# A change to a kernel

A Trainium2 kernel in raw Bass. Each change is traced through the code before it is run; then its result is given, and at the end why.

## The inputs

From the reference program:

~~~python
D_MODEL = 1024
BATCH = 1
SEQ = 256
DEPTH = 2
DEC_BATCH = 1
DEC_SEQ = 32
PAST_LEN = 128
CHUNK = 64
Q_BLOCK = 128
HEAD_DIM = 64
ROPE_THETA = 10000.0
N_HEADS_A = 4
N_KV_A = 2
WINDOW_A = 128
N_HEADS_B = 4
N_IDX_HEADS = 4
IDX_DIM = 64
TOPK_MAX = 256
N_HEADS_C = 4
N_HEADS_D = 4
Q_LORA = 256
KV_LORA = 128
NOPE_DIM = 64
ROPE_DIM = 32
V_DIM_D = 64
D_MIX = (N_HEADS_A + N_HEADS_B + N_HEADS_C) * HEAD_DIM + N_HEADS_D * V_DIM_D
D_FF = 2816
DN_ALPHA = (2 * DEPTH) ** 0.25
DN_BETA = (8 * DEPTH) ** -0.25
LN_EPS = 1e-5
RMS_EPS = 1e-6
IN_SPLITS = (
    N_HEADS_A * HEAD_DIM, N_KV_A * HEAD_DIM, N_KV_A * HEAD_DIM,
    N_HEADS_B * HEAD_DIM, HEAD_DIM, HEAD_DIM,
    N_IDX_HEADS * IDX_DIM, IDX_DIM, N_IDX_HEADS,
    N_HEADS_C * HEAD_DIM, N_HEADS_C * HEAD_DIM, N_HEADS_C * HEAD_DIM,
    Q_LORA, KV_LORA, ROPE_DIM,
)
D_IN = sum(IN_SPLITS)
kernel_name = 'hybrid_streaming_encoder_step'
_drawn_inputs = setup_inputs
def setup_inputs(seed: int = 0) -> dict:
    key = jax.random.key(seed)
    ks = jax.random.split(key, 24)
    def nrm(k, shape, scale):
        return jax.random.normal(k, shape, jnp.float32) * scale
    win = min(WINDOW_A, PAST_LEN)
    return {
        'x_prompt': nrm(ks[0], (BATCH, SEQ, D_MODEL), 1.0),
        'x_sample': nrm(ks[1], (DEC_BATCH, DEC_SEQ, D_MODEL), 1.0),
        'cache_a_k': nrm(ks[2], (DEPTH, DEC_BATCH, win, N_KV_A, HEAD_DIM), 1.0),
        'cache_a_v': nrm(ks[3], (DEPTH, DEC_BATCH, win, N_KV_A, HEAD_DIM), 1.0),
        'cache_b_k': nrm(ks[4], (DEPTH, DEC_BATCH, PAST_LEN, HEAD_DIM), 1.0),
        'cache_b_v': nrm(ks[5], (DEPTH, DEC_BATCH, PAST_LEN, HEAD_DIM), 1.0),
        'cache_b_kidx': nrm(ks[6], (DEPTH, DEC_BATCH, PAST_LEN, IDX_DIM), 1.0),
        'cache_c_k': nrm(ks[7], (DEPTH, DEC_BATCH, PAST_LEN, N_HEADS_C, HEAD_DIM), 1.0),
        'cache_c_v': nrm(ks[8], (DEPTH, DEC_BATCH, PAST_LEN, N_HEADS_C, HEAD_DIM), 1.0),
        'cache_d_ckv': nrm(ks[9], (DEPTH, DEC_BATCH, PAST_LEN, KV_LORA), 1.0),
        'cache_d_krope': nrm(ks[10], (DEPTH, DEC_BATCH, PAST_LEN, ROPE_DIM), 1.0),
        'ln_g': 1.0 + nrm(ks[11], (DEPTH, 3, D_MODEL), 0.02),
        'ln_b': nrm(ks[12], (DEPTH, 3, D_MODEL), 0.02),
        'ffn_gate': nrm(ks[13], (DEPTH, 2, D_MODEL, D_FF), D_MODEL ** -0.5),
        'ffn_up': nrm(ks[14], (DEPTH, 2, D_MODEL, D_FF), D_MODEL ** -0.5),
        'ffn_down': nrm(ks[15], (DEPTH, 2, D_FF, D_MODEL), DN_BETA * D_FF ** -0.5),
        'w_in': nrm(ks[16], (DEPTH, D_MODEL, D_IN), D_MODEL ** -0.5),
        'attn_sinks': nrm(ks[17], (DEPTH, N_HEADS_A), 0.5),
        'g_cq': 1.0 + nrm(ks[18], (DEPTH, Q_LORA), 0.02),
        'g_ckv': 1.0 + nrm(ks[19], (DEPTH, KV_LORA), 0.02),
        'w_uq': nrm(ks[20], (DEPTH, Q_LORA, N_HEADS_D * (NOPE_DIM + ROPE_DIM)), Q_LORA ** -0.5),
        'w_ukv': nrm(ks[21], (DEPTH, KV_LORA, N_HEADS_D * (NOPE_DIM + V_DIM_D)), KV_LORA ** -0.5),
        'w_o': nrm(ks[22], (DEPTH, D_MIX, D_MODEL), DN_BETA * D_MIX ** -0.5),
    }
def setup_inputs(seed=0):
    import zlib
    import numpy as np
    out = dict(_drawn_inputs(seed))
    spreads = {}
    factors = {'cache_c_k': 4.801,
     'cache_d_krope': 3.36,
     'attn_sinks': 54.134,
     'g_cq': 8.0,
     'g_ckv': 2.867}
    for name, (base, spread) in spreads.items():
        noise = np.random.default_rng([zlib.crc32(name.encode()), seed]).standard_normal(out[name].shape)
        drawn = base * np.exp(spread * noise) if base else spread * noise
        out[name] = __import__('jax').numpy.asarray(drawn.astype(out[name].dtype))
    for name, factor in factors.items():
        out[name] = (out[name] * factor).astype(out[name].dtype)
    return out
~~~

## The kernel

This version passes the check below. Parts that the changes do not touch are left out, as marked.

~~~python
from contextlib import ExitStack
import concourse.bass as bass
from concourse import mybir
ALU = mybir.AluOpType
ACT = mybir.ActivationFunctionType
F32 = mybir.dt.float32
F32R = mybir.dt.float32r
BF16 = mybir.dt.bfloat16
AX_X = mybir.AxisListType.X
P = 128
DEPTH = 2
D_MODEL, D_FF = 1024, 2816
SEQ, DEC, PAST = 256, 32, 128
TOK = SEQ + DEC
KEYS = TOK + PAST
SKEYS = PAST + DEC
KD = D_MODEL // P
# ... lines 18 to 21 left out
V_TOK = 484
# ... lines 23 to 28 left out
GU_CHUNKS = KF
# ... lines 30 to 36 left out
WO_AT = MIX_AT + MIX_CHUNKS
FFN1_AT = WO_AT + WO_CHUNKS
LAYER_CHUNKS = FFN1_AT + FFN_CHUNKS
TM_AT = MIX_AT + 2
POOL_LOW = tuple(range(WO_AT, FFN1_AT + 1))
NRAW, NSPLIT = 3, 3
TURN, ALONE = 6, 4
KEEP_CLOCK = 8
# ... lines 45 to 50 stand in the diff
    return MIX_AT + i + (TM_CHUNKS if i >= 2 else 0)
def fm_chunk(local):
    return local - MIX_AT - (TM_CHUNKS if local >= TM_AT else 0)
def chunk_width(local):
    for at in (FFN0_AT, FFN1_AT):
        if at + GU_CHUNKS <= local < at + FFN_CHUNKS:
            return DOWN_SPLIT[(local - at - GU_CHUNKS) % 3] * 256
    if TM_AT <= local < TM_AT + TM_CHUNKS:
# ... lines 59 to 75 left out
WO_ROW = {"A": 0, "B": 1, "C": 2, "D": 3}
SWAP_AT = (0, 4, 0, 6)
D_SWAP = 1
TM_BANK = (2, 3, 6)
PV_BANK = (0, 4, 2, 0)
WO_PARTS = (("C", "A"), ("B", "D"))
SLOT = {"A": lambda h: h, "C": lambda h: h, "B": lambda h: 2 * (h % 2) + h // 2, "D": lambda h: 2 * (h % 2) + h // 2}
def tile_bank(t):
    return (0, 1, 4, 5)[t] if t < 4 else 7 - t % 2
def encoder_program(nc, weights, x_in, ln_gb, rms_g, sinks, k_cache, v_cache, tables, mats, masks, kr_tables,
                    out_y, out_k, out_ka, out_v, out_vs, out_va):
    ctx = ExitStack()
    with ctx:
        at = [16512]
        def sb(name, shape, dt=F32, offset=None):
            size = 2 if dt == BF16 else 4
            n = size
            for d in shape[1:]:
                n *= d
            n = (n + 31) // 32 * 32
            if offset is None:
                offset = at[0]
                at[0] += n
            return nc.alloc_sbuf_tensor_at(name, shape, dt, offset=offset), offset + n
        raw, _ = sb("raw", [P, NRAW, CH])
        w_high, _ = sb("w_high", [P, NSPLIT, CH], F32R)
        w_low, _ = sb("w_low", [P, NSPLIT, CH], F32R)
        hT, _ = sb("hT", [P, KD, TOK])
        x_high, _ = sb("x_high", [P, KD, TOK], F32R)
        x_low, _ = sb("x_low", [P, KD, TOK], F32R)
        z_at = at[0]
        z, _ = sb("z", [P, KD, TOK])
        rope_x, e = sb("rope_x", [P, 2, 2, TOK], offset=z_at)
# ... lines 109 to 115 stand in the diff
        rg, _ = sb("rg", [P, DEPTH, 3])
        snk, _ = sb("snk", [P, DEPTH, 9])
        eps, _ = sb("eps", [P, 1])
        c_z, _ = sb("c_z", [P, 4, 448], offset=at[0])
        oc_high, e = sb("oc_high", [P, 2, TOK], F32R, offset=at[0])
        oc_low, _ = sb("oc_low", [P, 2, TOK], F32R, offset=e)
        zsq, _ = sb("zsq", [P, 2, TOK])
        zsum, _ = sb("zsum", [P, 2, TOK])
        zsqsum, _ = sb("zsqsum", [P, 2, TOK])
        rstd, _ = sb("rstd", [P, TOK])
        msq, _ = sb("msq", [P, TOK])
        var, _ = sb("var", [P, TOK])
        qs, _ = sb("qs", [P, 2, P])
# ... lines 129 to 140 left out
        kn, e = sb("kn", [P, 2, KEYS], offset=e)
        qn, e = sb("qn", [P, 2, TOK], offset=e)
        qd_rot, e = sb("qd_rot", [P, TOK], offset=e)
        cq_x, e = sb("cq_x", [P, 2, TOK], offset=e)
# ... lines 145 to 153 left out
        probT, e = sb("probT", [P, 1792], offset=e)
# ... lines 155 to 161 left out
        recip, e = sb("recip", [P, 9], offset=e)
        ends.append(e)
# ... lines 164 to 169 stand in the diff
        kr_a, kr_b, kr_t = (rope_a[:, :, :].rearrange("p j t -> p (j t)")[:, 96 * i:96 * i + 96].rearrange(
            "p (b h n) -> p b h n", b=3, h=2) for i in range(3))
        m_blk0, m_a1, m_c1 = msk[:, 0:128], msk[:, 128:384], msk[:, 384:640]
        m_strict, id_bf = msk[:, 640:896], msk[:, 896:1024]
        rep_bf, _ = sb("rep_bf", [32, P], BF16, offset=max(ends))
        def sem(name):
            return ctx.enter_context(nc.semaphore(name))
# ... lines 177 to 180 left out
        raw_landed = [sem(f"raw_landed{i}") for i in range(NRAW)]
# ... lines 182 to 187 left out
        h_ready = sem("h_ready")
# ... lines 189 to 191 left out
        z_ready = sem("z_ready")
        zsq_ready = sem("zsq_ready")
        zsq_added = sem("zsq_added")
        zsum_ready, zsqsum_ready = sem("zsum_ready"), sem("zsqsum_ready")
        mean_ready, stat_ready = sem("mean_ready"), sem("stat_ready")
        zx_high_ready, zx_low_ready = sem("zx_high_ready"), sem("zx_low_ready")
        mean_copied = sem("mean_copied")
        early_read, early_scaled = sem("early_read"), sem("early_scaled")
        msq_ready, var_ready = sem("msq_ready"), sem("var_ready")
# ... lines 201 to 206 stand in the diff
        latent_squared, latent_summed = sem("latent_squared"), sem("latent_summed")
# ... lines 208 to 223 left out
        part_ready, part_added = sem("part_ready"), sem("part_added")
# ... lines 225 to 232 left out
            return (0, 6, 4)[t % 3]
# ... lines 234 to 240 stand in the diff
            return (n // 3 + (n % 3 == 2)) * LAYER_CHUNKS + (MIX_AT, FFN1_AT, FFN0_AT)[n % 3]
        def early_before(n):
            return EARLY.index(n)
        def by_pool(c):
            return c % LAYER_CHUNKS in POOL_LOW and c > 1
        def landed(c):
            return 16 * (c // NRAW + (c % NRAW > 0))
# ... lines 248 to 251 left out
        def c_parts(h):
            return c_z[:, h, 0:256], c_z[:, h, 256:384], c_z[:, h, 384:416], c_z[0:32, h, 416:448]
# ... lines 254 to 261 stand in the diff
        block = ctx.enter_context(nc.Block())
        @block.sync
        def _(sp):
            def load(l, local, m):
                c = l * LAYER_CHUNKS + local
                n = chunk_width(local)
                src = weights[l, local, :, 0:n] if isinstance(m, int) else \
# ... lines 269 to 274 stand in the diff
                sp.dma_start(hT[:, 2 * pair:2 * pair + 2, :], x_in[:, 2 * pair:2 * pair + 2, :]).then_inc(x_landed[pair], 16)
            for l in range(DEPTH):
                local = int(l == 0)
                while local < LAYER_CHUNKS:
                    if local in (FFN0_AT + ALONE, FFN1_AT + ALONE):
                        with sp.Fori(0, TURNS) as m:
                            for u in range(TURN):
                                load(l, local + u, m)
# ... lines 283 to 286 left out
            for pair in range(4):
                sp.wait_ge(h_ready, KD * (3 * DEPTH - 1) + 2 * pair + 2)
                sp.dma_start(out_y[:, 2 * pair:2 * pair + 2, :], hT[:, 2 * pair:2 * pair + 2, :]).then_inc(y_stored, 16)
            sp.wait_ge(y_stored, 4 * 16)
        @block.gpsimd
        def _(pool):
# ... lines 293 to 298 left out
            def link(ins):
                links[0] += 1
                ins.then_inc(pool_link, 1)
                pool.wait_ge(pool_link, links[0])
# ... lines 303 to 312 stand in the diff
                pool.tensor_tensor(zsqsum[:, 0, :], zsqsum[:, 0, :], zsq[:, 0, :], ALU.add).then_inc(zsqsum_ready, 1)
            def low(l, local):
                c = l * LAYER_CHUNKS + local
                r, wh, wl = chunk(local)
                pool.wait_ge(low_ready, c)
                pool.wait_ge(high_ready, c + 1)
                for i in range(4):
                    n = slice(512 * i, 512 * i + 512)
                    ins = pool.tensor_tensor(wl[:, n], r[:, n], wh[:, n].bitcast(F32), ALU.subtract)
# ... lines 322 to 351 left out
        def _(pe):
            links = [0]
            def link(mm):
                links[0] += 1
                mm.then_inc(pe_link, 1)
                pe.wait_ge(pe_link, links[0])
# ... lines 358 to 361 left out
            def ffn(l, i):
                f, base = 2 * l + i, (FFN0_AT, FFN1_AT)[i]
                event = 3 * l + (0, 2)[i]
                def gate_up(t, k, m=0):
                    _, wh, wl = (a.rearrange("p (g k n) -> p g k n", g=2, k=KD) for a in chunk(base + t))
# ... lines 367 to 380 left out
                def first_two(k):
                    pe.wait_ge(x_high_ready, KD * event + k + 1)
                    both = []
                    for t in (1, 2):
                        _, wh, wl = (a.rearrange("p (g k n) -> p g k n", g=2, k=KD) for a in chunk(base + t))
# ... lines 386 to 392 left out
                    pe.wait_ge(x_low_ready, KD * event + k + 1)
# ... lines 394 to 405 left out
                else:
                    for k in range(KD):
                        first_two(k)
                    pe.wait_ge(early_read, early_before(event - 1) + 1)
# ... lines 410 to 416 left out
                for q in range(4):
                    if q > 1:
                        pe.wait_ge(z_ready, 5 * event + q - 1)
                    tile = 0
                    for third, n in enumerate(DOWN_SPLIT):
                        local = base + GU_CHUNKS + 3 * q + third
                        _, wh, wl = (a.rearrange("p (f n) -> p f n", f=n) for a in chunk(local))
                        pe.wait_ge(low_ready, l * LAYER_CHUNKS + local + 1)
# ... lines 425 to 427 left out
                        for j, d in order:
                            if q == 0 and d == 0:
                                pe.wait_ge(hid_low_ready, f * KF + tile + j + 1)
                            mm = three(ps[:, down_bank(q) + d, 0:TOK], wh[:, j, d * P:(d + 1) * P],
                                       wl[:, j, d * P:(d + 1) * P], hid_high[:, tile + j, :], hid_low[:, tile + j, :],
                                       tile + j == 0, tile + j == KF - 1)
                            if q == 3 and third == 2 and d == 0 and j == n - 1:
# ... lines 435 to 472 stand in the diff
                        pe.matmul(ps[:, 5, :], id_bf, bcast(m_blk0, 4), start=True, stop=True)
            def early_tile(n, k):
                c = next_chunks(n)
# ... lines 476 to 481 stand in the diff
                               k == 0, k == KD - 1)
                if k == KD - 1:
                    mm.then_inc(chunk_used, 1)
# ... lines 485 to 526 left out
            def masked(parts):
                for out, m in parts:
                    first = [P, 2] + list(m.shape[1:])
# ... lines 530 to 557 left out
            def scores_d():
# ... lines 559 to 584 left out
                for pairs, last in ((nope, False), (turned, True)):
                    for lo, hi, keys in ((256, 384, slice(TOK, KEYS)), (384, 416, slice(SEQ, TOK))):
                        for (i, g), (q, k) in zip(slots, pairs):
                            rows = 32 * (2 * g + i)
# ... lines 589 to 611 left out
            def values(name, h):
                if name == "D":
                    c = slice(64 * h, 64 * h + 64)
                    return v_d[:, 0, c], v_d[:, 1, c], v_d[:, 3, c], v_d[0:32, 2, c]
                c = {"A": V_A + 64 * (h // 2), "B": V_B, "C": V_C + 64 * h}[name]
                c = slice(c, c + 64)
                return v_tok[:, 0, c], v_tok[:, 1, c], v_past[:, c], v_tok[0:32, 2, c]
            def weighted(l, run):
# ... lines 620 to 627 left out
                outs = [ps[64 * (h % 2):64 * (h % 2) + 64, PV_BANK[run] + h // 2, :] for h in range(4)]
                slot = [SLOT[name](h) for h in range(4)]
                for h, o in enumerate(outs):
                    v0, v1, _, _ = values(name, h)
                    if name == "C":
                        a0, a1, _, _ = c_parts(h)
                        pe.matmul(o[:, 0:256], v0, a0, start=True, stop=False, skip_group_check=True)
                        pe.matmul(o[:, 128:256], v1, a1, start=False, stop=True, skip_group_check=True)
                    else:
                        p0, p10, p11 = (probT[:, 512 * b + 128 * slot[h]:512 * b + 128 * slot[h] + 128] for b in range(3))
                        pe.matmul(o[:, 0:128], v0, p0, start=True, stop=True, skip_group_check=True)
                        pe.matmul(o[:, 128:256], v0, p10, start=True, stop=False, skip_group_check=True)
# ... lines 640 to 654 stand in the diff
                        for g in range(2) for i in range(2)]
            def window(bank):
# ... lines 657 to 667 left out
            def out_projection(l, local, side, bank, rows, tiles=(0, 1)):
                _, wh, wl = (a.rearrange("p (k n) -> p k n", k=4) for a in chunk(local))
                pe.wait_ge(low_ready, l * LAYER_CHUNKS + local + 1)
                names = WO_PARTS[(local - WO_AT) // 2]
                pe.wait_ge(o_low_ready, 4 * l + RUN.index(names[rows[-1] // 2]) + 1)
# ... lines 673 to 678 left out
            def c_scores(l):
# ... lines 680 to 684 left out
                for h in range(4):
                    first = ps[:, 2 + h, :].rearrange("p (i c k) -> p i c k", i=2, c=2)[:, :, 0, :]
# ... lines 687 to 690 left out
                for i in range(2):
                    for lo, hi, keys, toks in ((0, 256, slice(0, 128), slice(0, 256)), (256, 384, slice(128, 256), slice(128, 256)),
                                               (384, 416, slice(TOK, KEYS), slice(SEQ, TOK)),
                                               (416, 448, slice(SEQ, TOK), slice(SEQ, TOK))):
                        rows = keys.stop - keys.start
# ... lines 696 to 709 left out
            def mixer(l):
                event = 3 * l + 1
                def weights_of(i):
                    return (a.rearrange("p (j k n) -> p j k n", j=len(FM_TILES[i]), k=KD) for a in chunk(fm_local(i))[1:])
                def first_four(k):
                    pe.wait_ge(x_high_ready, KD * event + k + 1)
                    both = []
                    for i in range(2):
                        wh, wl = weights_of(i)
                        if k == 0:
                            pe.wait_ge(low_ready, l * LAYER_CHUNKS + fm_local(i) + 1)
                        for j, t in enumerate(FM_TILES[i]):
                            out = ps[:, tile_bank(t), 0:TOK]
                            pe.matmul(out, wh[:, j, k, :], x_high[:, k, :], start=(k == 0), stop=False, skip_group_check=True)
                            pe.matmul(out, wl[:, j, k, :], x_high[:, k, :], start=False, stop=False, skip_group_check=True)
                            both.append((out, wh[:, j, k, :], j))
                    pe.wait_ge(x_low_ready, KD * event + k + 1)
                    for out, wh, j in both:
# ... lines 728 to 745 stand in the diff
                    for j, t in enumerate(FM_TILES[i]):
# ... lines 747 to 750 left out
                        for k in range(KD):
                            mm = three(ps[:, tile_bank(t), 0:TOK], wh[:, j, k, :], wl[:, j, k, :], x_high[:, k, :],
                                       x_low[:, k, :], k == 0, k == KD - 1)
                        mm.then_inc(chunk_used if t == FM_TILES[i][-1] else half_ready, 1)
                        after_tile(t)
                def after_tile(t):
# ... lines 757 to 778 left out
                    if t == 14:
                        pe.wait_ge(o_low_ready, 4 * l + 1)
                        pe.wait_ge(latent_squared, 2 * (l + 1))
                        pe.matmul(ps[:, 1, 0:TOK], ones, ckv_sq, start=True, stop=True).then_inc(latent_summed, 1)
                for k in range(KD):
                    first_four(k)
                for k in range(KD):
                    token_major(k)
                    if k == 1:
# ... lines 788 to 793 stand in the diff
                    project(i)
                local = WO_AT - 1
                _, wh, wl = chunk(local)
                uqh, uql = (a[:, 0:768].rearrange("p (k n) -> p k n", k=2) for a in (wh, wl))
                ukh, ukl = (a[:, 768:1280] for a in (wh, wl))
# ... lines 799 to 803 left out
                def d_values(bank):
                    for half in range(2):
                        lo, rows = ((0, 128), (128, 128), (256, 32), (288, 128))[2 * (bank - 4) + half]
# ... lines 807 to 813 left out
                pe.wait_ge(low_ready, l * LAYER_CHUNKS + local + 1)
# ... lines 815 to 854 left out
                pe.wait_ge(part_added, 4 * l + 4)
# ... lines 856 to 870 stand in the diff
            def link(ins):
                links[0] += 1
                ins.then_inc(act_link, 1)
                act.wait_ge(act_link, links[0])
# ... lines 875 to 879 left out
            def high_part(c, m=0):
                r, wh, _ = chunk(c % LAYER_CHUNKS)
                act.wait_ge(raw_landed[c % NRAW], 16 * TURN // NRAW * m + landed(c))
                if c >= NSPLIT:
                    act.wait_ge(chunk_used, TURN * m + (c - NSPLIT + 1))
                act.activation(wh, r, ACT.Copy).then_inc(high_ready, 1)
            def ffn(l, i):
                f, base = 2 * l + i, l * LAYER_CHUNKS + (FFN0_AT, FFN1_AT)[i]
                def high(t, m=0):
                    act.wait_ge(gated_ready, TURN * m + (f * KF + t + 1))
                    act.activation(hidden(hid_high, t, m), gated[:, t % 2, :], ACT.Copy).then_inc(hid_high_ready, 1)
# ... lines 891 to 926 left out
            def square(n, q):
                act.wait_ge(z_ready, 5 * n + q + 1)
                if q == 0:
                    act.activation(zsqsum[:, :, :], z[:, 0:2, :], ACT.Square).then_inc(zsq_ready, 1)
                    if n in EARLY:
                        act.activation(zx_high[:, :, TOK:ZW].rearrange("p k c -> p c k"), gb[:, n // 3, n % 3, :, :], ACT.Copy)
# ... lines 933 to 949 stand in the diff
                l, which = n // 3, n % 3
                act.wait_ge(mean_ready, n + 1)
                act.activation(msq[:, :], stat_banks(n)[0], ACT.Square, scale=1.0 / D_MODEL).then_inc(msq_ready, 1)
                if n in EARLY:
                    act.activation(minus_mean[:, :], stat_banks(n)[0], ACT.Copy, scale=-1.0 / D_MODEL).then_inc(mean_copied, 1)
# ... lines 955 to 966 left out
                for j in range(KD):
                    act.wait_ge(norm_ready, KD * n + j + 1)
                    act.activation(hT[:, j, :], z[:, j, :], ACT.Identity,
                                   bias=gb[:, l, which, 1, j:j + 1]).then_inc(h_ready, 1)
# ... lines 971 to 987 left out
            def copy_t(l, s):
                for g in ((0, 1, 2) if s == 0 else (0, 2)):
# ... lines 990 to 992 left out
                    act.activation(probT[:, 512 * g:512 * g + 512], ps[:, T_BANK[s][g], :], ACT.Copy).then_inc(t_copied_act, 1)
            def out_high(l, run):
                act.wait_ge(weighted_ready, 4 * l + run + 1)
                act.activation(o_halves(RUN[run])[0], ps[:, PV_BANK[run]:PV_BANK[run] + 2, 0:TOK],
                               ACT.Copy).then_inc(o_high_ready, 1)
            def mixer(l):
# ... lines 999 to 1005 left out
                def copy(dst, t, scale=1.0):
                    finished(t)
                    act.activation(dst, ps[:, tile_bank(t), 0:TOK], ACT.Copy, scale=scale).then_inc(proj_copied, 1)
# ... lines 1009 to 1022 left out
                act.wait_ge(h_ready, KD * (3 * l + 1))
                to_rope(0, 0)
                to_rope(0, 1)
                to_rope(1, 0)
# ... lines 1027 to 1036 stand in the diff
                act.wait_ge(logits_ready, 3 * l + 2)
                act.activation(relu_0, ps[:, 0:2, 0:256], ACT.Relu)
# ... lines 1039 to 1046 left out
                act.activation(kT[:, KR, 0:TOK], ps[:, 3, 0:TOK], ACT.Copy).then_inc(kr_copied, 1)
# ... lines 1048 to 1067 left out
                act.activation(cq_high[:, :, :], cq_x[:, :, :], ACT.Copy).then_inc(latent_high_ready, 1)
# ... lines 1069 to 1078 left out
                act.activation(ckv_high[:, :], kT[:, CKV, :], ACT.Copy).then_inc(latent_high_ready, 1)
                act.wait_ge(d_projected, 4 * l + 1)
                act.activation(qn[:, :, :], ps[:, 0:2, 0:TOK], ACT.Copy).then_inc(d_copied, 1)
# ... lines 1082 to 1084 left out
                act.activation(rope_x[:, 0, 0, :], ps[:, 0, 0:TOK], ACT.Copy).then_inc(d_copied, 1)
# ... lines 1086 to 1089 left out
                act.activation(kn[:, :, :], ps[:, 6:8, 0:KEYS], ACT.Copy).then_inc(d_copied, 1)
# ... lines 1091 to 1094 left out
                act.activation(v_d[:, 3, :], ps[:, 5, 256:512], ACT.Copy).then_inc(d_copied, 1)
# ... lines 1096 to 1108 left out
            for pair in range(4):
                act.wait_ge(first_landed[pair], 16)
                act.activation(first_part(w_high[:, 0, :], pair), first_part(raw[:, 0, :], pair),
                               ACT.Copy).then_inc(first_high if pair < 3 else high_ready, 1)
                act.wait_ge(x_landed[pair], 16)
                for j in (2 * pair, 2 * pair + 1):
                    act.activation(x_high[:, j, :], hT[:, j, :], ACT.Copy).then_inc(x_high_ready, 1)
# ... lines 1116 to 1123 left out
        def _(dve):
            links = [0]
            def link(ins):
                links[0] += 1
                ins.then_inc(dve_link, 1)
                dve.wait_ge(dve_link, links[0])
# ... lines 1130 to 1140 left out
            def low_part(c, m=0):
                r, wh, wl = chunk(c % LAYER_CHUNKS)
                dve.wait_ge(high_ready, TURN * m + (c + 1))
                dve.tensor_tensor(wl, r, wh.bitcast(F32), ALU.subtract).then_inc(low_ready, 1)
            def low_half(c, half):
# ... lines 1146 to 1148 left out
                r, wh, wl = (a.rearrange("p (h n) -> p h n", h=2)[:, half, :] for a in chunk(c % LAYER_CHUNKS))
# ... lines 1150 to 1153 left out
                ins = dve.tensor_tensor(wl, r, wh.bitcast(F32), ALU.subtract)
# ... lines 1155 to 1157 left out
            def ffn(l, i):
# ... lines 1159 to 1176 left out
                def early_gate():
# ... lines 1178 to 1180 left out
                    for g, out in ((0, silu_g[:, 0, :]), (1, gated[:, 0, :])):
                        ins = dve.scalar_tensor_tensor(out=out, in0=minus_mean[:, :], scalar=shift[:, g, 0:1],
# ... lines 1183 to 1191 left out
                    dve.scalar_tensor_tensor(out=gated[:, 0, :], in0=gated[:, 0, :], scalar=shift[:, 1, 1:2],
                                             in1=silu_g[:, 0, :], op0=ALU.add, op1=ALU.mult).then_inc(gated_ready, 1)
# ... lines 1194 to 1210 left out
            def residual(n, q, used, after):
# ... lines 1212 to 1215 left out
                for tiles in ((2 * q, 2),) if q < 3 else ((6, 1), (7, 1)):
                    at_, count = tiles
# ... lines 1218 to 1221 left out
                    zt, out = z[:, at_:at_ + count, :], ps[:, bank + at_ % 2:bank + at_ % 2 + count, 0:TOK]
                    if n % 3 == 1:
                        dve.tensor_tensor(zt, zt, out, ALU.add).then_inc(z_ready, 1)
                    else:
# ... lines 1226 to 1234 stand in the diff
                        early_low(n, 2)
                    early_low(n, 3)
                    low_half(after, 1)
                    return
                if q == 0:
# ... lines 1240 to 1251 stand in the diff
                if n % 3 != 1 or q == 1:
                    early_low(n, q)
            def early_low(n, q):
                if n not in EARLY:
# ... lines 1256 to 1266 left out
            def norm(n):
# ... lines 1268 to 1270 left out
                def center(j):
                    if n in EARLY:
                        dve.tensor_tensor(z[:, j, :], minus_mean[:, :], z[:, j, :], ALU.add).then_inc(centered, 1)
                        return
                    dve.scalar_tensor_tensor(out=z[:, j, :], in0=stat_banks(n)[0], scalar=-1.0 / D_MODEL, in1=z[:, j, :],
                                             op0=ALU.mult, op1=ALU.add).then_inc(centered, 1)
# ... lines 1277 to 1280 left out
                def high_first():
# ... lines 1282 to 1284 left out
                    dve.tensor_scalar(x_high[:, 0, :], z[:, 0, :], gb[:, l, which, 1, 0:1], None, ALU.add)                       .then_inc(x_high_ready, 1)
# ... lines 1286 to 1299 left out
                dve.tensor_scalar(var[:, :], var[:, :], 0.0, LN_EPS, ALU.max, ALU.add).then_inc(var_ready, 1)
# ... lines 1301 to 1314 left out
            def key_rotation(l):
# ... lines 1316 to 1323 left out
                for h in range(2):
                    ins = dve.tensor_tensor(kr_b[:, :, h, :], x[:, :, 1 - h, :], sin, ALU.mult)
                link(ins)
                dve.tensor_tensor(kr_t[:, :, 0, :], kr_a[:, :, 0, :], kr_b[:, :, 0, :], ALU.subtract)
                dve.tensor_tensor(kr_t[:, :, 1, :], kr_a[:, :, 1, :], kr_b[:, :, 1, :], ALU.add).then_inc(kr_roped, 1)
# ... lines 1329 to 1332 left out
            def rope_rest(l, r):
# ... lines 1334 to 1337 left out
                if tile is None:
                    dve.tensor_tensor(kT[0:64, KI, 0:TOK], rope_a[0:64, 0, :], rope_b[0:64, 0, :], ALU.add)
                    dve.tensor_tensor(kT[64:128, KB, 0:TOK], rope_a[64:128, 0, :], rope_b[64:128, 0, :], ALU.add)
                    ins = dve.tensor_tensor(kT[:, KA, 0:TOK], rope_a[:, 1, :], rope_b[:, 1, :], ALU.add)
                else:
                    if r >= 2:
                        for g in range(2):
                            rows = slice(64 * g, 64 * g + 64)
                            dve.tensor_tensor(qs[rows, r - 2, 64 * g:64 * g + 64].rearrange("p (i t) -> p i t", i=2),
                                              rope_a[rows, :, SEQ:TOK], rope_b[rows, :, SEQ:TOK], ALU.add)
                    ins = dve.tensor_tensor(qT[:, tile:tile + 2, :], rope_a[:, :, :], rope_b[:, :, :], ALU.add)
# ... lines 1349 to 1369 left out
            def indexer(l, g):
                dve.wait_ge(relu_ready, 3 * l + g + 1)
                at_ = [SLOT["B"](h) for h in range(4)]
# ... lines 1373 to 1384 left out
            def choose(first, last):
                for s in top_rounds[first:last]:
                    rows = slice(64, P) if s is s_blk0 else slice(0, P)
# ... lines 1388 to 1441 left out
            def mixer(l):
# ... lines 1443 to 1482 left out
                for j in range(2):
                    ins = dve.scalar_tensor_tensor(out=cq_x[:, j, :], in0=cq_x[:, j, :], scalar=rg[:, l, j:j + 1],
# ... lines 1485 to 1562 left out
def _pack_weights(ins, np):
# ... lines 1564 to 1578 left out
    for l in range(DEPTH):
# ... lines 1580 to 1602 left out
        for part, names in enumerate(WO_PARTS):
            rows = np.concatenate([np.arange(256 * WO_ROW[name], 256 * WO_ROW[name] + 256) for name in names])
            for half in range(2):
                w[l, WO_AT + 2 * part + half] = tiles(ins["w_o"][l][rows, 512 * half:512 * half + 512], 4)
    return w
def _constants(np, bf16):
# ... lines 1609 to 1615 stand in the diff
        p = np.arange(P)
        ang = (pos[None, :] * inv[p % half][:, None]).astype(np.float32).astype(np.float64)
# ... lines 1618 to 1620 left out
        mats[p, which, np.where(p % (2 * half) < half, p + half, p - half)] = 1.0
    i = np.arange(P)
    mats[i, 2, i] = 1.0
# ... lines 1624 to 1629 stand in the diff
        ang = (pos[P * b:P * b + n, None] * inv[None, :]).astype(np.float32).astype(np.float64)
        kr_tab[0:n, 0, b], kr_tab[0:n, 1, b] = np.cos(ang), np.sin(ang)
    masks = np.zeros((P, 1152), np.float32)
# ... lines 1633 to 1642 left out
def kernel(**inputs):
# ... lines 1644 to 1647 left out
    ins = {k: np.asarray(v) for k, v in inputs.items()}
    tab, mats, masks, kr_tab = _constants(np, ml_dtypes.bfloat16)
# ... lines 1650 to 1666 left out
    outs = {"out_y": (P, KD, TOK), "out_k": (DEPTH, P, 7, TOK), "out_ka": (DEPTH, P, 96),
# ... lines 1668 to 1686 left out
    return tuple(np.ascontiguousarray(a) for a in res)
~~~

## The check

Each version is built for the chip and then run in the instruction-level simulator with its race detector on. The run must end, and the outputs must be finite and agree with the reference within bounds. A version can fail by a data race, a semaphore race, a deadlock, NaN or inf, wrong values, a read of memory that it has not written, or a refusal by the build. The simulator fills memory that was never written with NaN and refuses most reads of bytes that still belong to an earlier tile.

## Change 1, to the kernel above

~~~diff
--- before.py
+++ after.py
@@ -45,6 +45,7 @@
 TURNS = (GU_CHUNKS - ALONE) // TURN
 assert TURNS * TURN + ALONE == GU_CHUNKS and TURN % NRAW == 0 and TURN % NSPLIT == 0
 EARLY = (1, 2, 4)
+EARLY_FFN, EARLY_MIX = 1, 3
 ZW = SEQ + DEC + 2
 assert LAYER_CHUNKS % NRAW == 0 and LAYER_CHUNKS % NSPLIT == 0
 def fm_local(i):
@@ -109,7 +110,7 @@
         rope_a, e = sb("rope_a", [P, 2, TOK], offset=e)
         rope_b, e = sb("rope_b", [P, 2, TOK], offset=e)
         tab, _ = sb("tab", [P, 2, 2, TOK])
-        mat, _ = sb("mat", [P, 6, P])
+        mat, _ = sb("mat", [P, 7, P])
         kr_tab, _ = sb("kr_tab", [P, 2, 3, 16])
         msk, _ = sb("msk", [P, 1024], BF16)
         gb, _ = sb("gb", [P, DEPTH, 3, 2, KD])
@@ -164,6 +165,8 @@
         assert max(ends) <= 229344 - 256, ends
         ps = ctx.enter_context(nc.psum_tensor("ps", [P, 8, 512], F32))
         swap_r, swap_a, ident, ones, minus_later, minus_ones = (mat[:, i, :] for i in range(6))
+        add_four = mat[:, 6, 0:32]
+        v_parts = kn[:, :, :].rearrange("p j t -> p (j t)")[:, 0:V_TOK]
         relu_0, relu_s = prob[:, 1, 0:512], [prob[0:32, 1, 512 + 320 * i:832 + 320 * i] for i in range(2)]
         cq_sq = prob[:, 1, 1152:1728].rearrange("p (j t) -> p j t", j=2)
         ckv_sq = prob[:, 1, 0:TOK]
@@ -201,6 +204,7 @@
         rstd_ready = sem("rstd_ready")
         centered, norm_ready = sem("centered"), sem("norm_ready")
         values_copied = sem("values_copied")
+        v_parts_ready, v_parts_copied, v_added = sem("v_parts_ready"), sem("v_parts_copied"), sem("v_added")
         half_ready, proj_copied = sem("half_ready"), sem("proj_copied")
         swapped = sem("swapped")
         roped = sem("roped")
@@ -234,7 +238,7 @@
         def down_bank(q):
             return (6, 4)[q % 2]
         def squares_added(n, q):
-            return 2 * n + q - (n + 1) // 3
+            return 2 * n + q
         def stat_banks(n):
             return ps[:, 2, 0:TOK], ps[:, 3, 0:TOK]
         def next_chunks(n):
@@ -254,8 +258,6 @@
         def o_halves(name):
             k = 2 * WO_ROW[name]
             return (oc_high[:, :, :], oc_low[:, :, :]) if name == "C" else (x_high[:, k:k + 2, :], x_low[:, k:k + 2, :])
-        def squares(n, q):
-            return (cq_x if n % 3 == 1 and q == 2 else zsq)[:, :, :]
         def chunk(local):
             n = chunk_width(local)
             return raw[:, local % NRAW, 0:n], w_high[:, local % NSPLIT, 0:n], w_low[:, local % NSPLIT, 0:n]
@@ -269,6 +271,8 @@
                     weights[l, bass.ds(TURN * m + local, 1), :, 0:n].rearrange("o p n -> (o p) n")
                 if c >= NRAW:
                     sp.wait_ge(low_ready, TURN * m + (c - NRAW + 1))
+                if local in (TM_AT + NRAW, TM_AT + NRAW + 1):
+                    sp.wait_ge(v_parts_ready, l + 1)
                 sp.dma_start(raw[:, local % NRAW, 0:n], src).then_inc(raw_landed[c % NRAW], 16)
             for pair in range(4):
                 sp.dma_start(first_part(raw[:, 0, :], pair), first_part(weights[0, 0], pair)).then_inc(first_landed[pair], 16)
@@ -303,10 +307,7 @@
             def square_sums(n):
                 for q in (1, 2):
                     pool.wait_ge(zsq_ready, 5 * n + q + 1)
-                    if n % 3 == 1 and q == 2:
-                        pool.tensor_tensor(zsqsum[:, :, :], zsqsum[:, :, :], squares(n, q), ALU.add).then_inc(zsqsum_ready, 1)
-                        return
-                    pool.tensor_tensor(zsqsum[:, :, :], zsqsum[:, :, :], squares(n, q), ALU.add).then_inc(zsq_added, 1)
+                    pool.tensor_tensor(zsqsum[:, :, :], zsqsum[:, :, :], zsq[:, :, :], ALU.add).then_inc(zsq_added, 1)
                     pool.wait_ge(zsq_added, squares_added(n, q))
                 link(pool.tensor_tensor(zsqsum[:, 0, :], zsqsum[:, 0, :], zsqsum[:, 1, :], ALU.add))
                 pool.wait_ge(zsq_ready, 5 * n + 4)
@@ -435,38 +436,23 @@
                                 mm.then_inc(tile6_ready, 1)
                         tile += n
                         mm.then_inc(chunk_used, 1)
-                stats_most(event)
-            def stats_most(n):
+            def stats(n):
                 if n == 0:
                     pe.wait_ge(const_landed, 8 * 16)
-                if n % 3 != 1:
-                    if n in EARLY:
-                        early_tile(n, 0)
-                    pe.wait_ge(zsum_ready, n + 1)
-                    pe.matmul(ps[:, 2, 0:TOK], ones, zsum[:, 0, :], start=True, stop=False, skip_group_check=True)
-                else:
-                    pe.wait_ge(zsum_ready, n + 1)
-                    for i in range(2):
-                        pe.matmul(ps[:, 2, 0:TOK], ones, zsum[:, i, :], start=(i == 0), stop=False, skip_group_check=True)
-            def stats_rest(n):
-                if n % 3 == 1:
-                    pe.wait_ge(zsqsum_ready, n + 1)
-                    for i in range(2):
-                        pe.matmul(ps[:, 3, 0:TOK], ones, zsqsum[:, i, :], start=(i == 0), stop=False, skip_group_check=True)
-                    pe.wait_ge(z_ready, 5 * n + 4)
-                    pe.matmul(ps[:, 2, 0:TOK], ones, z[:, 6, :], start=False, stop=False, skip_group_check=True)
-                    pe.wait_ge(zsq_ready, 5 * n + 4)
-                    pe.matmul(ps[:, 3, 0:TOK], ones, zsq[:, 0, :], start=False, stop=False, skip_group_check=True)
-                else:
-                    pe.wait_ge(zsqsum_ready, n + 1)
-                    pe.matmul(ps[:, 3, 0:TOK], ones, zsqsum[:, 0, :], start=True, stop=False, skip_group_check=True)
+                first = (0 if n not in EARLY else EARLY_MIX if n % 3 == 1 else EARLY_FFN)
+                for k in range(first):
+                    early_tile(n, k)
                 mean, square = stat_banks(n)
+                pe.wait_ge(zsum_ready, n + 1)
+                pe.matmul(mean, ones, zsum[:, 0, :], start=True, stop=False, skip_group_check=True)
+                pe.wait_ge(zsqsum_ready, n + 1)
+                pe.matmul(square, ones, zsqsum[:, 0, :], start=True, stop=False, skip_group_check=True)
                 pe.wait_ge(z_ready, 5 * (n + 1))
                 pe.matmul(mean, ones, z[:, 7, :], start=False, stop=True, skip_group_check=True).then_inc(mean_ready, 1)
                 pe.wait_ge(zsq_ready, 5 * (n + 1))
                 pe.matmul(square, ones, zsq[:, 1, :], start=False, stop=True, skip_group_check=True).then_inc(stat_ready, 1)
                 if n in EARLY:
-                    for k in range(0 if n % 3 == 1 else 1, KD):
+                    for k in range(first, KD):
                         early_tile(n, k)
                 elif n < 3 * DEPTH - 1:
                     for _ in range(KEEP_CLOCK):
@@ -476,6 +462,7 @@
                 _, wh, wl = (a.rearrange("p (g k n) -> p g k n", g=2, k=KD) for a in chunk(c % LAYER_CHUNKS))
                 if k == 0:
                     pe.wait_ge(low_ready, c + 1)
+                    pe.wait_ge(z_ready, 5 * n + 3)
                 pe.wait_ge(zx_low_ready, KD * early_before(n) + k + 1)
                 for g in range(2):
                     mm = three(ps[:, gate_bank(0) + g, 0:ZW], wh[:, g, k, :], wl[:, g, k, :], zx_high[:, k, :], zx_low[:, k, :],
@@ -640,15 +627,15 @@
                         pe.matmul(o[:, 128:256], v1, p11, start=False, stop=True, skip_group_check=True)
                 if name != "C":
                     pe.wait_ge(t_copied_dve, 5 * l + (1, 3, 5)[s])
-                for h, o in enumerate(outs):
-                    _, _, vp, vn = values(name, h)
-                    if name == "C":
-                        _, _, past, new = c_parts(h)
-                    else:
-                        past, new = (probT[0:rows, a + 32 * slot[h]:a + 32 * slot[h] + 32]
-                                     for rows, a in ((P, 1536), (32, 1664)))
-                    pe.matmul(o[:, 256:288], vp, past, start=True, stop=False, skip_group_check=True)
-                    mm = pe.matmul(o[:, 256:288], vn, new, start=False, stop=True, skip_group_check=True)
+                for past in (True, False):
+                    for h, o in enumerate(outs):
+                        v = values(name, h)[2 if past else 3]
+                        if name == "C":
+                            w = c_parts(h)[2 if past else 3]
+                        else:
+                            rows, at_ = (P, 1536) if past else (32, 1664)
+                            w = probT[0:rows, at_ + 32 * slot[h]:at_ + 32 * slot[h] + 32]
+                        mm = pe.matmul(o[:, 256:288], v, w, start=past, stop=not past, skip_group_check=True)
                 mm.then_inc(weighted_ready, 1)
             def halves(q0, k0, shared):
                 return [(qT[head(g), q0 + i, :], kT[head(g), k0 if shared else k0 + i, :])
@@ -728,18 +715,29 @@
                         mm = pe.matmul(out, wh, x_low[:, k, :], start=False, stop=(k == KD - 1), skip_group_check=True)
                         if k == KD - 1:
                             mm.then_inc(half_ready if j == 0 else chunk_used, 1)
+                def token_weights(k):
+                    return (a.rearrange("p (k n) -> p k n", k=4)[:, k % 4, :] for a in chunk(TM_AT + k // 4)[1:])
                 def token_major(k):
-                    _, wh, wl = (a.rearrange("p (k n) -> p k n", k=4) for a in chunk(TM_AT + k // 4))
+                    wh, wl = token_weights(k)
                     if k % 4 == 0:
                         pe.wait_ge(low_ready, l * LAYER_CHUNKS + TM_AT + k // 4 + 1)
-                    for b, (lo, hi) in enumerate(((0, 128), (128, 256), (256, 288))):
-                        out, kk = ps[0:hi - lo, TM_BANK[b], 0:V_TOK], k % 4
-                        pe.matmul(out, x_high[:, k, lo:hi], wh[:, kk, :], start=(k == 0), stop=False, skip_group_check=True)
-                        pe.matmul(out, x_high[:, k, lo:hi], wl[:, kk, :], start=False, stop=False, skip_group_check=True)
-                        mm = pe.matmul(out, x_low[:, k, lo:hi], wh[:, kk, :], start=False, stop=(k == KD - 1),
-                                       skip_group_check=True)
+                    if k == 4:
+                        sample_tokens()
+                    for b in range(2):
+                        out, toks = ps[:, TM_BANK[b], 0:V_TOK], slice(128 * b, 128 * b + 128)
+                        pe.matmul(out, x_high[:, k, toks], wh, start=(k == 0), stop=False, skip_group_check=True)
+                        pe.matmul(out, x_high[:, k, toks], wl, start=False, stop=False, skip_group_check=True)
+                        mm = pe.matmul(out, x_low[:, k, toks], wh, start=False, stop=(k == KD - 1), skip_group_check=True)
                     if k % 4 == 3:
                         mm.then_inc(chunk_used, 1)
+                def sample_tokens():
+                    pe.wait_ge(h_ready, KD * event)
+                    for k in range(KD):
+                        w = chunk(TM_AT + k // 4)[0].rearrange("p (k n) -> p k n", k=4)[:, k % 4, :]
+                        rows = slice(32 * (k % 4), 32 * (k % 4) + 32)
+                        mm = pe.matmul(ps[rows, TM_BANK[2], 0:V_TOK], hT[:, k, SEQ:TOK], w, start=(k < 4), stop=(k >= 4),
+                                       skip_group_check=True)
+                    mm.then_inc(v_parts_ready, 1)
                 def project(i):
                     wh, wl = weights_of(i)
                     pe.wait_ge(low_ready, l * LAYER_CHUNKS + fm_local(i) + 1)
@@ -788,6 +786,8 @@
                         swap(l, 0, SWAP_AT[0])
                     if k == 4:
                         swap(l, 1, SWAP_AT[1])
+                pe.wait_ge(v_parts_copied, l + 1)
+                pe.matmul(ps[0:32, TM_BANK[2], 0:V_TOK], add_four, v_parts, start=True, stop=True).then_inc(v_added, 1)
                 indexer_second_block(l)
                 indexer_first_block(l)
                 for i in range(2, FM_CHUNKS):
@@ -856,15 +856,14 @@
                 out_projection(l, WO_AT + 2, 1, 2, BOTH).then_inc(chunk_used, 1)
                 out_projection(l, WO_AT + 3, 0, 0, BOTH).then_inc(wo_ready, 1)
                 out_projection(l, WO_AT + 3, 1, 6, BOTH, (0,)).then_inc(tile6_ready, 1)
-                stats_most(event)
                 out_projection(l, WO_AT + 3, 1, 6, BOTH, (1,)).then_inc(chunk_used, 1)
             for l in range(DEPTH):
                 ffn(l, 0)
-                stats_rest(3 * l)
+                stats(3 * l)
                 mixer(l)
-                stats_rest(3 * l + 1)
+                stats(3 * l + 1)
                 ffn(l, 1)
-                stats_rest(3 * l + 2)
+                stats(3 * l + 2)
         @block.scalar
         def _(act):
             links = [0]
@@ -933,17 +932,16 @@
                     early_high(n, 0)
                     early_high(n, 1)
                 else:
-                    if q == 2 and n % 3 != 1:
-                        act.wait_ge(zsq_added, squares_added(n, 1))
+                    if q > 1:
+                        act.wait_ge(zsq_added, squares_added(n, q - 1))
                     if q == 3:
-                        act.wait_ge(zsq_added, squares_added(n, 1 if n % 3 == 1 else 2))
                         act.activation(zsq[:, 0, :], z[:, 6, :], ACT.Square).then_inc(zsq_ready, 1)
                         early_high(n, 6)
                         act.wait_ge(z_ready, 5 * (n + 1))
                         act.activation(zsq[:, 1, :], z[:, 7, :], ACT.Square).then_inc(zsq_ready, 1)
                         early_high(n, 7)
                         return
-                    act.activation(squares(n, q), z[:, 2 * q:2 * q + 2, :], ACT.Square).then_inc(zsq_ready, 1)
+                    act.activation(zsq[:, :, :], z[:, 2 * q:2 * q + 2, :], ACT.Square).then_inc(zsq_ready, 1)
                     early_high(n, 2 * q)
                     early_high(n, 2 * q + 1)
             def norm(n):
@@ -1027,10 +1025,14 @@
                 high_until(base + 4)
                 high_until(base + 5)
                 to_rope(1, 1)
+                act.wait_ge(v_parts_ready, l + 1)
+                act.activation(v_parts, ps[:, TM_BANK[2], 0:V_TOK], ACT.Copy).then_inc(v_parts_copied, 1)
                 high_until(base + 6)
                 act.wait_ge(chunk_used, base + 4)
                 for b in (1, 0, 2):
                     rows = 32 if b == 2 else 128
+                    if b == 2:
+                        act.wait_ge(v_added, l + 1)
                     act.activation(v_tok[0:rows, b, :], ps[0:rows, TM_BANK[b], 0:V_TOK], ACT.Copy).then_inc(values_copied, 1)
                 act.wait_ge(logits_ready, 3 * l + 1)
                 act.activation(relu_l[:, :], ps[:, 4:6, :], ACT.Relu).then_inc(relu_ready, 1)
@@ -1226,9 +1228,8 @@
                         dve.scalar_tensor_tensor(out=zt, in0=hT[:, at_:at_ + count, :], scalar=DN_ALPHA,
                                                  in1=out, op0=ALU.mult, op1=ALU.add).then_inc(z_ready, 1)
                     if at_ == 6:
-                        if n % 3 != 1:
-                            dve.wait_ge(z_ready, 5 * n + 4)
-                            dve.tensor_tensor(zsum[:, 0, :], zsum[:, 0, :], z[:, 6, :], ALU.add).then_inc(zsum_ready, 1)
+                        dve.wait_ge(z_ready, 5 * n + 4)
+                        dve.tensor_tensor(zsum[:, 0, :], zsum[:, 0, :], z[:, 6, :], ALU.add).then_inc(zsum_ready, 1)
                 zq = z[:, 2 * q:2 * q + 2, :]
                 if q == 3:
                     if n % 3 == 1:
@@ -1240,12 +1241,8 @@
                     early_low(n, 0)
                     return
                 dve.wait_ge(z_ready, 5 * n + q + 1)
-                ins = dve.tensor_tensor(zsum[:, :, :], z[:, 0:2, :] if q == 1 else zsum[:, :, :], zq, ALU.add)
-                if n % 3 == 1 and q == 2:
-                    ins.then_inc(zsum_ready, 1)
-                else:
-                    link(ins)
-                if n % 3 != 1 and q == 2:
+                link(dve.tensor_tensor(zsum[:, :, :], z[:, 0:2, :] if q == 1 else zsum[:, :, :], zq, ALU.add))
+                if q == 2:
                     link(dve.tensor_tensor(zsum[:, 0, :], zsum[:, 0, :], zsum[:, 1, :], ALU.add))
                 if n % 3 == 1 and q == 1:
                     low_half(after, 0)
@@ -1609,7 +1606,7 @@
     pos = np.arange(TOK, dtype=np.float32)
     pos[SEQ:] += PAST - SEQ
     tab = np.zeros((P, 2, 2, TOK), np.float32)
-    mats = np.zeros((P, 6, P), np.float32)
+    mats = np.zeros((P, 7, P), np.float32)
     kr_tab = np.zeros((P, 2, 3, 16), np.float32)
     for which, half in ((0, 16), (1, 32)):
         inv = np.power(np.float32(10000.0), -np.arange(half, dtype=np.float32) / np.float32(half)).astype(np.float32)
@@ -1624,6 +1621,7 @@
     mats[:, 3, :] = 1.0
     mats[:, 4, :] = np.where(i[:, None] >= i[None, :], -1.0, 0.0)
     mats[:, 5, :] = -1.0
+    mats[i, 6, i % 32] = 1.0
     inv = np.power(np.float32(10000.0), -np.arange(16, dtype=np.float32) / np.float32(16)).astype(np.float32)
     for b in range(3):
         n = min(P, TOK - P * b)
~~~

### Trace

1. Hunks in order.
   - Constants: `EARLY_FFN, EARLY_MIX = 1, 3`.
   - `mat` grows from 6 to 7 planes (512 bytes per partition). `add_four` is plane 6, and `v_parts` is a 484-column view of `kn`.
   - Three new semaphores. `squares_added` becomes 2n+q, and `squares` is removed (the cq_x detour goes).
   - SP `load`: a new wait for TM_AT+3 and TM_AT+4.
   - Pool `square_sums`: one path. PE `stats`: replaces `stats_most` and `stats_rest`, with one or three early tiles first. `early_tile`: an added `z_ready` wait.
   - `weighted`: past and new loops swapped. `token_major`: two token blocks only, with `sample_tokens` at k=4 in bank 6. The `add_four` matmul follows.
   - Mixer tail: `stats_most` removed. ACT `square`: waits changed. ACT mixer: `v_parts` copy and `v_added` wait.
   - DVE: `zsum` folded for every n. Host: `mats` plane 6.

2. Space and constants. `mat` adds 512 bytes ahead of the shared arena. The assert is `max(ends) <= 229344 - 256`. The arena's lines are partly left out, so no total can be formed. `mats[i, 6, i % 32] = 1.0` gives `add_four` shape [128, 32] with a one at (i, i mod 32), so `add_four.T @ v_parts` sums partitions r, r+32, r+64 and r+96 into row r. That is the intended fold. The host array has 7 planes too. The DRAM declaration is left out.

3. `sample_tokens` arithmetic. For k=0 the output is `ps[0:32, 6, 0:484]`, stationary `hT[:, 0, 256:288]` ([128, 32]), moving raw [128, 484]. For k=3 the rows are 96:128. k=4 returns to rows 0:32 with start False and stop True. Does the start at k=1 spoil k=0? The Trainium skill's PSUM page gives a zero region of bank times the written 32-partition quadrants, so the four groups are independent. Each quadrant gets two terms: 0 and 4, 1 and 5, 2 and 6, 3 and 7. All eight K-tiles appear once. Both operands are F32, 484 columns are 1936 bytes, one bank, and the start partitions 0/32/64/96 are legal column tiles.

4. Is `raw` still intact when PE reads it? TM_AT and TM_AT+1 sit in slots TM_AT%3 and (TM_AT+1)%3. The next loads there are TM_AT+3 and TM_AT+4, exactly the two that now wait `v_parts_ready >= l+1`. The increment is on the last matmul, and matmuls complete in order. Landing is covered because `low_ready` for TM_AT+1 is waited at k=4, and DVE's low follows ACT's high, which follows `raw_landed`. `hT` is covered by `h_ready >= 8*event`: for l=0 that is 8, for l=1 32, the same numbers as ACT's `KD * (3 * l + 1)`.

5. Can the SP wait close a cycle? PE reaches k=4 needing `low_ready` of base+4 (base = MIX_AT chunk), where chunk base+3 needs `chunk_used` base+1, given by the first four tiles. ACT before its own `v_parts_ready` wait runs `high_until(base + 4)`, `high_until(base + 5)` and `to_rope(1, 1)`. If `high_until(base + 5)` includes chunk base+5, it needs the load gated by `v_parts_ready` and `chunk_used` base+3, which k=3 gives. PE issues `sample_tokens` before `swap(l, 1, ...)`, so neither blocks it. The body of `to_rope` is left out, but it preceded k=4's swap before as well. No cycle appears.

6. The `v_parts` round trip. ACT writes 484 columns of `kn` after `v_parts_ready`. PE waits `v_parts_copied >= l+1`, then overwrites `ps[0:32, 6]`, so the WAR on bank 6 is ordered. ACT waits `v_added >= l+1` before the b=2 copy, which is also last in (1, 0, 2), so `values_copied` reaching 3l+3 still implies bank 6 was read. The later `kn` copy by ACT follows `v_added`, so PE's read of `v_parts` is finished. Layer 1's write follows a full FFN. Whether other arena tensors share `kn`'s bytes at this moment depends on left-out lines. The window closes before the indexer begins.
   Bank 6 is otherwise idle from k=0 to 7: tiles 0 to 3 use 0, 1, 4, 5, blocks use 2, 3, and the swaps use 0, 1 and 4, 5.

7. `squares_added`. Pool increments `zsq_added` at q=1 and q=2 for every n: n=0 gives 1, 2; n=1 gives 3, 4; n=5 gives 11, 12. Formula: 2n+1, 2n+2. It agrees. ACT at q=2 waits 2n+1 before rewriting `zsq`, at q=3 waits 2n+2. `zsq_ready` rises five times per n, so Pool's 5n+2, 5n+3 and 5n+4 are right. `zsqsum_ready` rises once per n, after tile 6 is added.

8. DVE sum. At q=1: z0,1 + z2,3. At q=2: + z4,5, linked, then half 1 into half 0, linked. At tile 6: wait 5n+4, add z6, `zsum_ready` once. PE adds z7. The mean has eight tiles and the square sum likewise. Formerly the mixer fed two halves plus z6 from PE, and no such matmul remains to count z6 twice.

9. Early tiles before the statistics. For n=1, k=0..2 write banks 0, 1. Those held out-projection tiles 4, 5 (`WO_AT + 3, 0, 0`), read by DVE at q=2. `pe.wait_ge(z_ready, 5 * n + 3)` waits for 8, the third increment of that event. That closes the overwrite. Bank 2 held q=1, read before `zsum_ready`. `zx_low_ready` for k=2 comes from `early_low(n, 1)`, kept at q=1 for the mixer, so no dependence on statistics. For k=3 onward the loop starts at `first`, so none is skipped or repeated.
   Chunk FFN1_AT is in POOL_LOW. If Pool does it after `square_sums`, those sums need only z and ACT's squares, and all out-projections are issued before `stats`. No cycle. For n=2 one tile comes first, as before; n=0, 3, 5 have none.

10. Removing `stats_most` before tile 7 only moves the tile 7 projection forward. It writes bank 7, while DVE reads tile 6 from bank 6. It depends on no statistic.

11. `weighted`. With past first for h=0..3, starts fall on (partitions 0:64, bank b), (64:128, b), (0:64, b+1), (64:128, b+1), four separate bank-quadrant sets. Then the new terms accumulate in the same four. Columns 0:256 were already finished, and clearing bits leaves their data. Operand indices 2 and 3 match vp/past and vn/new, with rows 128 and 32. The last matmul still signals.

12. Weighing. No printed line yields a fault. The riskiest new access is PE's read of `raw` and the reuse of `kn`. The first is closed by `sp.wait_ge(v_parts_ready, l + 1)`, the second by `v_parts_copied` and `v_added`. Residual risk lies in the unseen arena overlay of `kn` and the 512 extra bytes. The forecast is that it will pass.

Verdict before the run: it passes the check (chance of passing: 82 in 100).

### Result

The version passed the check. It also gave the right result on a Trainium2 chip.

## Why change 1 passed

A near version failed with a data race:

~~~text
PsumBankConflict: PSUM bank conflict (core 0): PE WRITE(ps) and the earlier DVE READ(ps) both use PSUM bank 0, partitions 0-31, and nothing orders them: the earlier instruction is DVE instruction #282 and engine PE is only synchronized with DVE instructions through #275.
Prior Instruction I-9468 : DVE TensorTensor wait:S[part_added]>=3 out=[dt.float32@z_55_set+1152:[[2304, 128], [1, 576]]] in=[dt.float32@z_55_set+1152:[[2304, 128], [1, 576]], dt.float32@ps_set:[[4096, 128], [512, 2], [1, 288]]] op=AluOpType.add  update:S[z_ready]++1
[cut]
~~~

From that version to this one:

~~~diff
--- before.py
+++ after.py
@@ -463,4 +463,5 @@
                 if k == 0:
                     pe.wait_ge(low_ready, c + 1)
+                    pe.wait_ge(z_ready, 5 * n + 3)
                 pe.wait_ge(zx_low_ready, KD * early_before(n) + k + 1)
                 for g in range(2):
~~~

The easiest place to break is PE's early tiles, now issued before any statistics matmul. In `stats` the mixer case runs `early_tile` for k = 0, 1, 2 ahead of `pe.wait_ge(zsum_ready, n + 1)`. They write banks 0 and 1, where `out_projection(l, WO_AT + 3, 0, 0, BOTH)` left tiles 4 and 5. Their operands prove too little: tiles 0 to 3 of the `zx` parts are finished by `early_low` at q = 1, before DVE reads tiles 4 and 5 at q = 2.

The near version lacks only `pe.wait_ge(z_ready, 5 * n + 3)`. Its message names that pair: a DVE add over two banks from bank 0, into `z` at element 1152 = 4 × 288, waiting `part_added>=3` and raising `z_ready`; against it, a PE write to bank 0. PE is synchronized only through DVE #275, the reader is #282. The PE instruction is not named; `early_tile` is likely, since the added wait there removes the failure.

With the line, n = 1 waits for 8 and n = 4 for 23, the third increment of each event, raised by that read. In the old kernel the `zsum_ready` wait of `stats_most` stood before the mixer's early tiles and covered it. The deciding rule, two engines on one bank and quadrant must be ordered, comes from the message and the Trainium skill's PSUM page.

The trace in hindsight. The forecast was right. Step 9 decided it: it places tiles 4 and 5 in banks 0 and 1, sees that `zx_low_ready` for k=2 comes from q = 1, and closes the overwrite with `z_ready` at 8. Recounted, n = 1 gives 5 + 3 = 8. Step 12 ranked `raw` and `kn` as riskiest, while the near run failed at bank 0. Steps 2, 5 and 6 rested on left-out lines: the arena total, `high_until` and `to_rope`, and what shares `kn`'s bytes. The pass settles these for this version: it fits, it does not hang, and the overlay does no harm seen in the run.

To carry over. When matmuls are moved ahead of a semaphore wait, check what else that wait ordered: here the `zsum_ready` wait also protected DVE's read of the PSUM banks that the early tiles overwrite, and the operand waits did not reach that far.
